# A change to a kernel

A Trainium2 kernel in raw Bass. Each change is traced through the code before it is run; then its result is given, and at the end why.

## The inputs

From the reference program:

~~~python
D_MODEL = 1024
BATCH = 1
SEQ = 128
DEPTH = 2
DEC_BATCH = 1
DEC_SEQ = 256
PAST_LEN = 128
GRID_W = 64
N_EVEN = (DEPTH + 1) // 2
N_ODD = DEPTH // 2
N_MOD = 6
EPS = 1e-6
SSD_HEADDIM = 64
SSD_HEADS = D_MODEL // SSD_HEADDIM
D_SSD = SSD_HEADS * SSD_HEADDIM
SSD_GROUPS = 4
SSD_STATE = 128
SSD_CHUNK = 128
CONV_W = 5
CONV_CH = D_SSD + 2 * SSD_GROUPS * SSD_STATE
D_SGU = D_MODEL
SGU_GROUPS = 4
SGU_GDIM = D_SGU // SGU_GROUPS
SGU_CHUNK = 128
IN_COLS = D_SSD + CONV_CH + 2 * SSD_HEADS + 2 * D_SGU
MLA_HEADS = 8
Q_RANK = 384
KV_RANK = 256
QK_NOPE = 128
QK_ROPE = 64
V_HEAD = 128
QK_DIM = QK_NOPE + QK_ROPE
ROPE_AXIS = QK_ROPE // 2
ROPE_THETA = 10000.0
Q_BLOCK = 128
D_FF = 2816
N_EXPERTS = 8
TOP_K = 2
MOE_BLOCK = 128
kernel_name = 'hybrid_ssd_sgu_mla_dit_step'
~~~

The reference program's inputs, by name, type and shape:

~~~text
x_prompt: float32 [1, 128, 1024]
x_sample: float32 [1, 256, 1024]
c: float32 [1, 1024]
state_ssm: float32 [1, 1, 2, 16, 64, 128]
cache_ckv: float32 [1, 1, 128, 256]
cache_kpe: float32 [1, 1, 128, 64]
c_ctx: float32 [1024]
w_mod: float32 [2, 1024, 6144]
b_mod: float32 [2, 6144]
w_in: float32 [1, 1024, 5152]
conv_w: float32 [1, 5, 2048]
conv_b: float32 [1, 2048]
dt_bias: float32 [1, 2, 16]
a_log: float32 [1, 2, 16]
d_skip: float32 [1, 16]
ssd_norm: float32 [1, 1024]
sgu_norm: float32 [1, 1024]
w_sp: float32 [1, 4, 128, 128]
b_sp: float32 [1, 4, 128]
w_out: float32 [1, 2048, 1024]
ffn_w_gate: float32 [1, 1024, 2816]
ffn_w_up: float32 [1, 1024, 2816]
ffn_w_down: float32 [1, 2816, 1024]
w_dq: float32 [1, 1024, 384]
q_a_norm: float32 [1, 384]
w_uq: float32 [1, 384, 1536]
w_dkv: float32 [1, 1024, 320]
kv_a_norm: float32 [1, 256]
w_ukv: float32 [1, 256, 2048]
q_norm: float32 [1, 192]
k_norm: float32 [1, 192]
w_o: float32 [1, 1024, 1024]
router: float32 [1, 1024, 8]
moe_w_gate: float32 [1, 8, 1024, 2816]
moe_w_up: float32 [1, 8, 1024, 2816]
moe_w_down: float32 [1, 8, 2816, 1024]
~~~

## The kernel

This version passes the check below. Parts that the changes do not touch are left out, as marked.

~~~python
from contextlib import ExitStack
import numpy as np
import concourse.bass as bass
from concourse import mybir
F32 = mybir.dt.float32
I32 = mybir.dt.int32
U32 = mybir.dt.uint32
ACT = mybir.ActivationFunctionType
ALU = mybir.AluOpType
AXX = mybir.AxisListType.X
P = 128
D = 1024
KT = D // P
NT = 3
# ... lines 15 to 40 left out
NPIECE, PGROUPS = 3, 4
# ... lines 42 to 78 left out
def hybrid_trunk(nc, x_prompt, x_sample, c, state_ssm, cache_ckv, cache_kpe, c_ctx, w_mod, b_mod,
# ... lines 80 to 84 left out
    with ctx:
# ... lines 86 to 97 left out
        beyond, before = CST[:, 4 * P:5 * P], CST[:, 5 * P:6 * P]
# ... lines 99 to 114 left out
        arena = sb("arena", [P, ARENA])
# ... lines 116 to 158 left out
        first_p = first_a.rearrange("p (b t) -> p b t", b=2)
        mid, ends = mid_a[:, 0:HTOK], mid_a[:, HTOK:]
        gate_up = gu_a.rearrange("p (s n) -> p s n", s=2)
        xsum = HTXN[:, KT * TOK:].rearrange("p (s k t) -> p s k t", s=4, k=4)
        ftmp = tmp_a.rearrange("p (b n) -> p b n", b=2)
        (v4_a, kt_a, kp_a, qt_a, qp_a, kq_a, ckvT_a, ckv_a, kpe_a, qaT_a) = lay(
            [KTILES * D, MH * 512, 4 * 512, MH * TOK, 4 * TOK, 2 * MH * QK, 2 * 512, KTILES * KVR, KTILES * ROPE, 3 * TOK])
        VV = v4_a.rearrange("p (k n) -> p k n", k=KTILES)
        kTn = kt_a.rearrange("p (h t) -> p h t", h=MH)
        kTr = kp_a.rearrange("p (h t) -> p h t", h=4)
        qTn = qt_a.rearrange("p (h t) -> p h t", h=MH)
        qTr = qp_a.rearrange("p (h t) -> p h t", h=4)
        kq_v = kq_a.rearrange("p (b n) -> p b n", b=2)
        KQN = kq_v[:, :, 0:D].rearrange("p b (h n) -> p b h n", h=MH)
        KQR = kq_v[:, :, D:].rearrange("p b (h n) -> p b h n", h=MH)
        ckvT = ckvT_a.rearrange("p (k t) -> p k t", k=2)
        ckv = ckv_a.rearrange("p (k n) -> p k n", k=KTILES)
        kpe = kpe_a.rearrange("p (k n) -> p k n", k=KTILES)
        qaT = qaT_a.rearrange("p (k t) -> p k t", k=3)
        xn_a = HTXN[:, KT * TOK:]
        qa = xn_a[:, 0:3 * QR].rearrange("p (t n) -> p t n", t=NT)
        junk = xn_a[:, 1152:1152 + MH * QK]
        rt = xn_a[:, 1152:1152 + 1024].rearrange("p (b h a m) -> p b h a m", b=4, h=MH, a=2)
        PR = kq_a[:, 0:4 * TOK].rearrange("p (b n) -> p b n", b=4)
        PT = [kq_a[:, 4 * TOK:4 * TOK + 896]] + [xn_a[:, 896 * n:896 * n + 896] for n in range(3)]
        OT = HT
# ... lines 185 to 190 stand in the diff
        early_y = XN
        yt = yt_a.rearrange("p (i g n) -> p i g n", i=NPIECE, g=PGROUPS)
        yx = xrow.rearrange("p (i g) n -> p i g n", i=NPIECE)
        slot_t = yt_a[:, D:D + PGROUPS * TOK].rearrange("p (g t) -> p g t", g=PGROUPS)
        gate_q = yt_a[:, D + PGROUPS * TOK:D + PGROUPS * TOK + 2 * QD].rearrange("p (s n) -> p s n", s=2)
        y_gated = [yt[:, 0], sgm[:, 1]]
        gate_by_token = sgm_a[:, 2 * D:2 * D + TOK]
        late_y = HTXN[:, 0:NT * D].rearrange("p (t d) -> p t d", t=NT)
        PS = yt_a[:, 0:NT * P].rearrange("p (t s) -> p t s", t=NT)
        ring_a = ring[:, :, :].rearrange("p s n -> p (s n)")
        mslot = ([arena[:, MOE_ARENA + n * MSLOT:MOE_ARENA + (n + 1) * MSLOT] for n in (2, 3, 4, 5, 0, 1)]
                 + [ring_a[:, n * MSLOT:(n + 1) * MSLOT] for n in range(RING * SLOT // MSLOT)])
        small = sb("small", [P, 8 * 96])
        dtx, dtu, dtw, dtv, dtA, csn, tot, ecs = (small[:, 96 * n:96 * (n + 1)] for n in range(8))
        den = dtw
        etot = dtv
        aexp, dtt = small2[:, 0:32], small2[:, 32:128]
        lg = small[:, 0:24].rearrange("p (t e) -> p t e", t=NT)
        top = small[:, 24:48].rearrange("p (t e) -> p t e", t=NT)
        idxf = small[:, 48:72].rearrange("p (t e) -> p t e", t=NT)
        oh1 = small[:, 96:120].rearrange("p (t e) -> p t e", t=NT)
        sel = small[:, 120:144].rearrange("p (t e) -> p t e", t=NT)
        limits = small[:, 72:72 + NW]
        over_128, fourth = small[:, 80:88], small[:, 88:96]
        rank = small[:, 144:171].rearrange("p (t e) -> p t e", t=NT)
        gpair = small[:, 208:220]
# ... lines 217 to 230 left out
        idxu = sb("idxu", [P, NT, 8], U32)
        idx = sb("idx", [P, 32], I32)
        dest_i, out_i, order_i, base_i = idx[:, 0:6], idx[:, 8:14], idx[:, 16:24], idx[:, 24:32]
        vtab = sb("vtab", [P, 1], I32)
        nmx, psum_ = stat[:, 112:136], stat[:, 136:160]
        BANK2 = [ctx.enter_context(nc.psum_tensor(f"banks{n}", [P, 1024], F32)) for n in range(BANKS // 2)]
        PSUM = [BANK2[b // 2][:, 512 * (b % 2):512 * (b % 2) + 512] for b in range(BANKS)]
        def sems(*names):
            return [sem(n) for n in names]
        ring_full = [sem(f"ring_full{s}") for s in range(RING)]
        mslot_full = [sem(f"mslot_full{s}") for s in range(MRING)]
        bank_full = [sem(f"bank_full{b}") for b in range(BANKS)]
        bank_free = [sem(f"bank_free{b}") for b in range(BANKS)]
        chunk_used, w_used = sems("chunk_used", "w_used")
        x_loaded, const_loaded, small_loaded, prow_loaded, wsp_loaded, st_loaded, cache_loaded = sems(
            "x_loaded", "const_loaded", "small_loaded", "prow_loaded", "wsp_loaded", "st_loaded", "cache_loaded")
        banks_zero, = sems("banks_zero")
        state_out, kv_out, y_out = sems("state_out", "kv_out", "y_out")
        dve_step, = sems("dve_step")
        sq_done, ms_ready, rt_ready = sems("sq_done", "ms_ready", "rt_ready")
        xn_ready, x_updated, mod_ready, sv_ready = sems("xn_ready", "x_updated", "mod_ready", "sv_ready")
        mod_half, svz_zero, svz_ready = sems("mod_half", "svz_zero", "svz_ready")
        raw_zero, conv_done, cv_ready, vn_ready = sems("raw_zero", "conv_done", "cv_ready", "vn_ready")
        dt_arg, dt_exp, dt_w, dt_ln, dt_ready, dta_ready = sems("dt_arg", "dt_exp", "dt_w", "dt_ln", "dt_ready", "dta_ready")
        cs_ready, end_ready, ex_ready = sems("cs_ready", "end_ready", "ex_ready")
        dtden_ready, xde_ready, st_upd = sems("dtden_ready", "xde_ready", "st_upd")
        y_begun, r_ready, rf_ready, cd_ready, wm_ready, y_ready, yn_ready = sems("y_begun", "r_ready", "rf_ready", "cd_ready", "wm_ready", "y_ready", "yn_ready")
# ... lines 258 to 264 stand in the diff
        dest_ready, out_ready, order_ready, x_filled = sems("dest_ready", "out_ready", "order_ready", "x_filled")
        xe_written, y_written = sems("xe_written", "y_written")
        early_loaded, late_loaded = sems("early0", "early1", "early2"), sems("late0", "late1", "late2")
        y_filled, = sems("y_filled")
        xrow_loaded = sem("xrow_loaded")
        MOD_ORDER = [0, 2, 1, 3]
        MOD_GROUP = {"scan": [(0, j) for j in range(4, 10)],
                     "ffn": [(0, 10), (0, 11)] + [(1, j) for j in range(5)],
                     "mla": [(1, j) for j in range(5, 12)]}
        MOD_READY = {(0, 2): 2, (0, 5): 3, (1, 2): 4, (1, 5): 4}
        SCAN_MODS = {0: 4, 1: 5, 2: 6, 4: 7, 6: 8, 8: 9}
        def kmaj(w):
            return w.rearrange("(k p) n -> p k n", p=P)
        chunks, where, released = [], {}, {}
        full_at = [0] * RING
        def chunk(label, *parts):
            s = len(chunks) % RING
            full_at[s] += 16 * len(parts)
            where[label] = (s, full_at[s])
            chunks.append((label, parts))
        def mod_chunk(layer, j):
            chunk(("mod", layer, j), (0, kmaj(w_mod[layer])[:, :, 512 * j:512 * j + 512]))
        def ff_chunks(label, wg, wu, wd):
            for j, (f0, n) in enumerate(GU):
                chunk((label, "gu", j), (0, kmaj(wg)[:, :, P * f0:P * (f0 + n)]),
                      (2048, kmaj(wu)[:, :, P * f0:P * (f0 + n)]))
# ... lines 291 to 344 left out
        def drained(label):
            b, n = place[label]
            return bank_free[b], n
# ... lines 348 to 407 left out
        def act_done(j, i, e):
            return act_ready, ACT_TURNS.index((j, i, e)) + 1
        def act_before(j, i, e):
            n = ACT_TURNS.index((j, i, e))
            same = [m for m in range(n) if ACT_TURNS[m][1] == i]
            return (act_ready, same[-1] + 1) if same else None
        def x_turned(i, e):
            return xe_ready, X_TURNS.index((i, e))
        TILES = [("k", 3), ("k", 0), ("k", 1), ("k", 2), ("q", 0), ("q", 1), ("q", 2)]
# ... lines 417 to 426 left out
        x_rows = nc.dram_tensor("expert_rows", [ROWS + TOK, D], F32, kind="Internal").ap()
        y_rows = nc.dram_tensor("expert_out", [ROWS + TOK, D], F32, kind="Internal").ap()
        block = ctx.enter_context(nc.Block())
        @block.tensor
        def _(pe):
# ... lines 432 to 453 left out
            def blocks(label, sources, ready=None, n=0):
# ... lines 455 to 458 left out
                for k, src in enumerate(sources):
                    last = tp(bank[:, k * P:(k + 1) * P], src, ident)
# ... lines 461 to 811 left out
            def expand(i):
                kind, t = TILES[i]
                if kind == "k":
# ... lines 815 to 844 left out
            for i in range(len(TILES)):
# ... lines 846 to 850 left out
                last_k = i + 1 < len(TILES) and TILES[i + 1][0] == "k" and all(kind == "q" for kind, _ in TILES[i + 2:])
# ... lines 852 to 904 left out
            def rows_again(t):
                for half in range(2):
                    blocks(("h2", t, half), [HT[:, 4 * half + k, t * P:(t + 1) * P] for k in range(4)])
            rows_again(0)
            pe.wait_ge(*drained("lg_lanes"))
            bank, full = fill("lg")
            for t in range(NT):
                last = mm(bank[:, 8 * t:8 * t + 8], lg_lanes[:, t * P:(t + 1) * P], pick[:, 0:NE], start=True, stop=True)
            last.then_inc(full, 1)
            rows_again(1)
            bank, full = fill("rank")
            keep_awake(bank, 3)
            pe.wait_ge(sel_ready, 1)
            tiles = sel.rearrange("p t e -> p (t e)")
            mm(bank[:, 0:24], before, tiles, start=True, stop=False)
            mm(bank[:, 24:48], ones, tiles, start=False, stop=False)
            mm(bank[:, 8:24], ones, tiles[:, 0:16], start=False, stop=False)
            mm(bank[:, 16:24], ones, tiles[:, 0:8], start=False, stop=True).then_inc(full, 1)
            rows_again(2)
            for t in range(2):
                pe.wait_ge(*drained(("h2", t, 0)))
                pe.wait_ge(*drained(("h2", t, 1)))
            pe.wait_ge(ps_ready, 1)
            for q in range(2):
                bank, full = fill(("ga0", q))
                for t in range(NT):
                    if q == 0 and t == 2:
# ... lines 932 to 938 stand in the diff
            for b in range(BANKS):
                moe_base[b] = fills[b]
            owed = [0]
            def moe_fill(label, e):
                b, n = MOE_AT[label, e]
                pe.wait_ge(bank_free[2 * b], moe_base[2 * b] + n - 1)
                if n == 1:
                    pe.wait_ge(bank_free[2 * b + 1], moe_base[2 * b + 1])
                return BANK2[b], bank_full[2 * b]
            def settle(ins):
                if owed[0]:
                    ins.then_inc(moe_used, owed[0])
                    owed[0] = 0
            def pieces_of(groups):
                return -(-groups // PGROUPS)
            def hidden(e, groups, kind, j, pieces, last_use=True, claim=True):
                banks = {i: moe_fill((kind, j, i), e) for i in pieces}
                here = [gi for gi in range(groups) if gi // PGROUPS in pieces]
                n = NJ[j]
                for kp in range(4):
                    pe.wait_ge(*moe_landed((kind, j, kp), e))
                    wt = moe_part((kind, j, kp), e, 4 * n)
                    for k in (2 * kp, 2 * kp + 1):
                        for gi in here:
                            bank, full = banks[gi // PGROUPS]
                            at = 256 * (gi % PGROUPS)
                            for q in range(4):
                                last = mm(bank[32 * q:32 * q + 32, at:at + n], xe[:, gi, k, :], wt[:, k % 2, q * n:(q + 1) * n],
                                          start=(k == 0 and gi % 2 == 0), stop=(k == KT - 1 and (gi % 2 == 1 or gi == groups - 1)))
                                if k == 0 and gi == here[0] and q == 0:
                                    settle(last)
                            if k == KT - 1 and (gi % PGROUPS == PGROUPS - 1 or gi == here[-1]):
# ... lines 971 to 973 left out
                    if kp == 1 and claim:
                        absent(e, groups, [(kind, j, i) for i in range(NP[e])])
# ... lines 976 to 1019 left out
            def rows_to_tokens(e, groups):
# ... lines 1021 to 1023 left out
                for t in range(NT):
                    pe.wait_ge(y_gated_ready, 1 if t == 0 else 2)
                    if t == 2:
                        pe.wait_ge(x_updated, 3 * NT + 4 * NT + 2)
                    for g in range(groups):
                        for q in range(4):
# ... lines 1030 to 1032 left out
                            if g == groups - 1 and q % 2 == 1:
                                last.then_inc(tokens_full, 1)
            def expert(e, groups):
# ... lines 1036 to 1040 left out
                for j in range(3):
                    if (e, j) == (0, 0):
                        hidden(e, groups, "g", 0, [0], count == 1, False)
                        hidden(e, groups, "u", 0, [0], count == 1, False)
                        if count > 1:
                            for i in range(1, count):
                                pe.wait_ge(*x_turned(i, 0))
                            for kind in ("g", "u"):
                                hidden(e, groups, kind, 0, list(range(1, count)))
                        else:
                            for kind in ("g", "u"):
                                absent(e, groups, [(kind, 0, i) for i in range(NP[e])])
                        continue
                    for kind in ("g", "u"):
                        hidden(e, groups, kind, j, list(range(count)))
# ... lines 1056 to 1092 left out
        def _(act):
# ... lines 1094 to 1097 left out
            def square_sum(label, col, src, junk_):
# ... lines 1099 to 1102 left out
                act_fn(junk_, src, ACT.Square, accum_out=root_at(label)[1][:, col:col + 1]).then_inc(sq_done, 1)
# ... lines 1104 to 1107 left out
            def evacuate(label, pairs):
                act.wait_ge(*filled(label))
                for out, src in pairs:
                    last = copy(out, src)
                last.then_inc(drained(label)[0], 1)
            def bank_of(label):
                return PSUM[place[label][0]]
            def mod_row(layer, j):
# ... lines 1116 to 1118 left out
                evacuate(("mr", layer, j), [(mrow[:, n % 2, :], bank_of(("mr", layer, j))[:, :])])
            def mod_group(name, before_it):
                act.wait_ge(*filled(before_it))
                evacuate(("mr", name), [(mrow[:, 0, :], bank_of(("mr", name))[:, :])])
# ... lines 1123 to 1136 left out
            def gates(n, sides=(0, 1)):
                for s in sides:
                    for half in range(2):
                        evacuate(("gb", n, s, half), [(GB[:, s, 512 * half:512 * half + 512], bank_of(("gb", n, s, half))[:, :])])
# ... lines 1141 to 1165 left out
            for out, src in ((dtb_r, dt_bias.rearrange("a d h -> a (d h)")), (alog_r, a_log.rearrange("a d h -> a (d h)")),
                             (dsk_r, d_skip), (qn_r, q_norm), (kn_r, k_norm), (kvn_r, kv_a_norm), (sgn_r, sgu_norm)):
                act.dma_start(out, src.to_broadcast([P, src.shape[1]])).then_inc(small_loaded, 16)
# ... lines 1169 to 1179 left out
            for ct in range(CCT):
# ... lines 1181 to 1183 left out
                evacuate(("xbc", ct, "p"), [(raw[:, ct % 4, PAD:PAD + P], b[:, 0:P]),
                                            (raw[:, ct % 4, 2 * PAD + P:2 * PAD + P + LAT], b[:, P:TOK])])
                if ct == 3:
                    evacuate("wsp", [(wspT[:, :, :].rearrange("p g t -> p (g t)"), bank_of("wsp")[:, :])])
                if ct == 11:
                    evacuate("dt_lanes", [(dt_lanes, bank_of("dt_lanes")[:, 0:TOK])])
# ... lines 1190 to 1199 left out
            for j in range(2):
                for t in range(NT):
                    evacuate((("v", j, "p"), t), [(V[:, t, 512 * j:512 * j + 512], bank_of((("v", j, "p"), t))[:, :])])
# ... lines 1203 to 1207 left out
            for j in range(2):
                for t in range(NT):
                    evacuate((("u", j, "p"), t), [(U[:, t, 512 * j:512 * j + 512], bank_of((("u", j, "p"), t))[:, :])])
            for t in range(NT):
                evacuate(("xs", t, 0), [(XS[:, t, 0:512], bank_of(("xs", t, 0))[:, :])])
                evacuate(("xs", t, 2), [(BT[:, t, :], bank_of(("xs", t, 2))[:, :])])
# ... lines 1214 to 1218 left out
            for d in range(2):
                for half in range(2):
                    evacuate(("st", d, half), [(stT[:, d, 512 * half:512 * half + 512], bank_of(("st", d, half))[:, :])])
# ... lines 1222 to 1227 left out
            for d in range(2):
                for half in range(2):
                    evacuate(("cst", d, half), [(cst[:, d, 4 * half:4 * half + 4, :].rearrange("p i n -> p (i n)"), bank_of(("cst", d, half))[:, :])])
# ... lines 1231 to 1261 left out
            for t in range(NT):
                for half in range(2):
                    label = ("yu", t, half)
                    evacuate(label, [(YT[:, 8 + 4 * half:12 + 4 * half, t * P:(t + 1) * P], bank_of(label)[:, :].rearrange("p (k t) -> p k t", k=4))])
# ... lines 1266 to 1297 left out
            def ckv_turned(t):
                evacuate(("ckvT", t), [(ckvT[:, :, t * P:(t + 1) * P], bank_of(("ckvT", t))[:, 0:2 * P].rearrange("p (k t) -> p k t", k=2))])
            def expanded(i):
                kind, t = TILES[i]
                if i >= 2:
                    act.wait_ge(*filled(("hT", i - 2, 2)))
                for j in range(4):
                    if kind == "k":
                        b = bank_of(("kv", t, j))[:, :].rearrange("p (h n) -> p h n", h=2)
                        evacuate(("kv", t, j), [(KQN[:, i % 2, 2 * j:2 * j + 2, :], b[:, :, 0:NOPE]),
                                                (VV[:, t, 256 * j:256 * j + 256].rearrange("p (h n) -> p h n", h=2), b[:, :, NOPE:])])
                    else:
                        b = bank_of(("q", t, j))[:, 0:384].rearrange("p (h n) -> p h n", h=2)
                        evacuate(("q", t, j), [(KQN[:, i % 2, 2 * j:2 * j + 2, :], b[:, :, 0:NOPE]),
                                               (KQR[:, i % 2, 2 * j:2 * j + 2, :], b[:, :, NOPE:])])
                if kind == "k":
# ... lines 1314 to 1319 left out
                for j in range(4):
                    act.wait_ge(*drained((kind if kind == "q" else "kv", t, j)))
# ... lines 1322 to 1327 left out
            def turned(i):
                kind, t = TILES[i]
                n_to, r_to = (kTn, kTr) if kind == "k" else (qTn, qTr)
                gain = 0 if kind == "k" else 1
# ... lines 1332 to 1339 left out
            for t in range(NT):
                evacuate(("dkv_p", t), [(ckv[:, t, :], bank_of(("dkv_p", t))[:, 0:KVR]), (kpe[:, t, :], bank_of(("dkv_p", t))[:, KVR:KVR + ROPE])])
# ... lines 1342 to 1345 left out
            for t in range(NT):
                evacuate(("dq_p", t), [(qa[:, t, :], bank_of(("dq_p", t))[:, 0:QR])])
# ... lines 1348 to 1363 left out
            mod_group("mla", ("mc", "ffn"))
            turned(len(TILES) - 1)
            def probs_turned(n):
                h, t = HEAD_TILES[n]
                b = bank_of(("pT", n))
                if t == 0:
                    pair = (PT[h % 4][:, 0:P], b[:, 0:P])
                else:
                    pair = (PT[h % 4][:, P:896].rearrange("p (k q) -> p k q", k=3)[:, :, (t - 1) * P:t * P],
                            b[:, 0:TOK].rearrange("p (k q) -> p k q", k=3))
                evacuate(("pT", n), [pair])
            for n, (h, t) in enumerate(HEAD_TILES):
                kn = P if t == 0 else TOK
                act.wait_ge(mx_ready, n + 1)
                if n >= 4:
                    act.wait_ge(*filled(("pT", n - 4)))
                act_fn(PR[:, n % 4, 0:kn], bank_of(("s", n))[:, 0:kn], ACT.Exp, bias=nmx[:, n:n + 1], scale=QK ** -0.5,
                       accum_out=psum_[:, n:n + 1]).then_inc(drained(("s", n))[0], 1)
                if n >= 2:
                    probs_turned(n - 2)
            probs_turned(len(HEAD_TILES) - 2)
            probs_turned(len(HEAD_TILES) - 1)
            gates(2)
            norm_squares(3)
            root(("n", 3), NT)
            gates(3, (0,))
# ... lines 1390 to 1396 stand in the diff
            act.wait_ge(ex8_arg, 1)
            act_fn(gpair[:, 0:3], gpair[:, 0:3], ACT.Exp).then_inc(ex8_ready, 1)
            def gated(j, i, e):
                act.wait_ge(*moe_filled(("g", j, i), e))
                if act_before(j, i, e):
                    act.wait_ge(*act_before(j, i, e))
                act_fn(sgm[:, i, 0:held(e, i), 0:NJ[j]], by_group(moe_banks_of(("g", j, i), e), held(e, i), NJ[j]),
                       ACT.Silu).then_inc(moe_drained(("g", j, i), e)[0], 1)
            for e in range(NE):
                for j in range(3):
                    for i in pieces_in_order(j, e):
                        gated(j, i, e)
                if e == LAST:
                    break
                if e % 2 == 1:
                    act.wait_ge(*x_turned(NP[e + 1] - 1, e + 1))
                elif e > 0:
                    act.wait_ge(y_written, 64 * (e - 1))
                for i in reversed(range(NP[e])):
                    act.wait_ge(*moe_filled(("y", i), e))
                    copy((yx if e % 2 else yt)[:, i, 0:held(e, i)], by_group(moe_banks_of(("y", i), e), held(e, i), QD)).then_inc(moe_drained(("y", i), e)[0], 1)
        @block.vector
        def _(dve):
            v = nc.vector
            steps = [0]
            def then(ins):
                steps[0] += 1
                ins.then_inc(dve_step, 1)
                dve.wait_ge(dve_step, steps[0])
            def note(ins):
                steps[0] += 1
                ins.then_inc(dve_step, 1)
                return steps[0]
            def bank_of(label):
                return PSUM[place[label][0]]
            def inverse_root(label, n, width):
                i, cols = root_at(label)
# ... lines 1434 to 1685 left out
            def combine(n):
                kind, p1 = n % 2, first_p[:, n % 2, :]
                out = gate_up[:, kind, :]
# ... lines 1689 to 1727 left out
            def head_norm(i):
                kind, t = TILES[i]
# ... lines 1730 to 1737 left out
                gain = kn_r if kind == "k" else qn_r
# ... lines 1739 to 1756 left out
            def turned(i):
                kind, t = TILES[i]
                n_to = kTn if kind == "k" else qTn
                label = ("hT", i, 1)
                dve.wait_ge(*filled(label))
                v.tensor_scalar(n_to[:, 4:8, t * P:(t + 1) * P], bank_of(label)[:, :].rearrange("p (k t) -> p k t", k=4),
                                gcol[:, 0:1] if kind == "k" else gcol[:, 1:2], None, ALU.mult).then_inc(drained(label)[0], 1)
# ... lines 1764 to 1800 left out
            head_out(MH - 2)
            head_out(MH - 1)
            for j, (n0, w_) in enumerate(WO_COLS):
                gated_update("wo", j, n0, w_, j == len(WO_COLS) - 1, 2)
            dve.wait_ge(x_updated, 3 * NT)
            normalise(3)
            modulated(3, 1, 3)
            dve.wait_ge(*filled("lg"))
            v.tensor_copy(lg, bank_of("lg")[:, 0:24].rearrange("p (t e) -> p t e", t=NT)).then_inc(drained("lg")[0], 1)
            dve.wait_ge(*drained("lg"))
            for t in range(NT):
                last = v.max(top[:, t, :], lg[:, t, :])
            then(last)
            for t in range(NT):
                last = v.max_index(idxu[:, t, :], top[:, t, :], lg[:, t, :])
            then(last)
            then(v.tensor_copy(idxf, idxu[:, :, :]))
            for t in range(NT):
                v.tensor_scalar(oh1[:, t, :], iota[:, 0:8], idxf[:, t, 0:1], None, ALU.is_equal)
                last = v.tensor_scalar(sel[:, t, :], iota[:, 0:8], idxf[:, t, 1:2], None, ALU.is_equal)
            then(last)
            v.tensor_tensor(sel, sel, oh1, ALU.add).then_inc(sel_ready, 1)
            v.memset(rank, -1.0)
            for n, w_ in enumerate(WIDTHS[:-1]):
                v.memset(limits[:, n:n + 1], float(w_))
            v.memset(key[:, 0:1], float(NE * ROWS))
# ... lines 1827 to 1833 stand in the diff
            v.tensor_reduce(cnt, bank_of("rank")[:, 24:48].rearrange("p (t e) -> p e t", t=NT), AXX, ALU.add).then_inc(drained("rank")[0], 1)
            then(v.tensor_scalar(rank[:, :, 0:8], rank[:, :, 0:8], -1.0, None, ALU.add))
            for t in range(NT):
# ... lines 1837 to 1843 stand in the diff
            def own(a):
                return a.unsqueeze(2).broadcast_to([P, NE, NE])
            then(v.scalar_tensor_tensor(key[:, 1:8], cnt[:, 1:8], float(NE), iota[:, 1:8], ALU.mult, ALU.subtract))
            then(v.tensor_tensor(versus, other(key), own(key), ALU.is_gt))
            then(v.tensor_reduce(beaten, versus, AXX, ALU.add))
            v.tensor_scalar(tmp8, beaten, -2.0, float(2 * NE - 1), ALU.mult, ALU.add)
            v.tensor_scalar(over_128[:, 1:8], cnt[:, 1:8], float(P), None, ALU.is_gt)
            then(v.tensor_scalar(fourth, beaten, 4.0, None, ALU.is_equal))
            v.scalar_tensor_tensor(place_at, beaten, 2.0, tmp8, ALU.mult, ALU.min)
            v.scalar_tensor_tensor(fourth, beaten, 6.0, fourth, ALU.is_equal, ALU.subtract)
            then(v.tensor_reduce(over_128[:, 0:1], over_128[:, 1:8], AXX, ALU.add))
            then(v.tensor_scalar(over_128[:, 0:1], over_128[:, 0:1], 3.5, 4.0, ALU.is_gt, ALU.mult))
            then(v.scalar_tensor_tensor(place_at, fourth, over_128[:, 0:1], place_at, ALU.mult, ALU.add))
            then(v.tensor_tensor(among, other(place_at), own(iota[:, 0:8]), ALU.is_equal))
            then(v.tensor_tensor(versus, among, other(cnt), ALU.mult))
            then(v.tensor_reduce(cnt_at, versus, AXX, ALU.add))
            then(v.tensor_tensor(versus[:, :, 0:NW], cnt_at.unsqueeze(2).broadcast_to([P, NE, NW]),
                                 limits.unsqueeze(1).broadcast_to([P, NE, NW]), ALU.is_gt))
            then(v.tensor_reduce(vsum, versus[:, :, 0:NW], AXX, ALU.add))
            then(v.tensor_tensor(tmp8, vsum, pow8, ALU.mult))
            then(v.tensor_reduce(packed, tmp8, AXX, ALU.add))
            v.tensor_copy(vtab[:, :], packed).then_inc(route_ready, 1)
            then(v.tensor_tensor(versus, other(place_at), own(place_at), ALU.is_lt))
            then(v.tensor_tensor(versus, versus, other(cnt), ALU.mult))
            then(v.tensor_reduce(base, versus, AXX, ALU.add))
            then(v.tensor_tensor(rank_at, rank[:, :, 0:8], base.unsqueeze(1).broadcast_to([P, NT, NE]), ALU.add))
# ... lines 1870 to 1874 left out
            v.tensor_copy(dest_i, small[:, 256:262]).then_inc(dest_ready, 1)
# ... lines 1876 to 1879 left out
            v.tensor_copy(xe[:, 0:PGROUPS, 4:8, :].rearrange("p g k t -> p k g t"),
                          bank_of(("ga0", 1))[:, :].rearrange("p (k g t) -> p k g t", k=4, g=PGROUPS)).then_inc(drained(("ga0", 1))[0], 1)
            then(v.tensor_tensor(versus, among, other(iota[:, 0:8]), ALU.mult))
            then(v.tensor_reduce(turn_of, versus, AXX, ALU.add))
            v.tensor_copy(order_i, turn_of).then_inc(order_ready, 1)
            dve.wait_ge(ex8_ready, 1)
            then(v.tensor_scalar(gpair[:, 3:6], gpair[:, 0:3], 1.0, None, ALU.add))
            then(v.reciprocal(gpair[:, 3:6], gpair[:, 3:6]))
            then(v.tensor_tensor(gpair[:, 6:9], gpair[:, 0:3], gpair[:, 3:6], ALU.mult))
            then(v.tensor_tensor(early, dest[:, 0, :], dest[:, 1, :], ALU.min))
            then(v.tensor_tensor(late, dest[:, 0, :], dest[:, 1, :], ALU.max))
            then(v.tensor_tensor(sooner, dest[:, 0, :], dest[:, 1, :], ALU.is_lt))
            then(v.tensor_scalar(later, sooner, -1.0, 1.0, ALU.mult, ALU.add))
            then(v.tensor_tensor(ge, sooner, gpair[:, 3:6], ALU.mult))
            then(v.tensor_tensor(gtmp, later, gpair[:, 6:9], ALU.mult))
            then(v.tensor_tensor(ge, ge, gtmp, ALU.add))
            then(v.tensor_tensor(gl, later, gpair[:, 3:6], ALU.mult))
            then(v.tensor_tensor(gtmp, sooner, gpair[:, 6:9], ALU.mult))
            then(v.tensor_tensor(gl, gl, gtmp, ALU.add))
            then(v.tensor_copy(early_late[:, 0:3], early))
            then(v.tensor_scalar(gtmp, late, base_at[:, 7:8], NOROW, ALU.is_ge, ALU.mult))
            then(v.tensor_tensor(early_late[:, 3:6], late, gtmp, ALU.add))
            then(v.tensor_scalar(gtmp, late, base_at[:, 7:8], None, ALU.is_lt))
            then(v.tensor_tensor(gl_before, gl, gtmp, ALU.mult))
            then(v.tensor_scalar(last_slot, late, base_at[:, 7:8], None, ALU.subtract))
            v.tensor_copy(out_i, early_late).then_inc(out_ready, 1)
# ... lines 1906 to 1912 stand in the diff
                for half in range(2):
                    dve.wait_ge(*drained(("gb", 3, s, half)))
            def product(j, i, e):
                dve.wait_ge(*moe_drained(("g", j, i), e))
                dve.wait_ge(*moe_filled(("u", j, i), e))
                a = sgm[:, i, 0:held(e, i), 0:NJ[j]]
                v.tensor_tensor(a, a, by_group(moe_banks_of(("u", j, i), e), held(e, i), NJ[j]), ALU.mult).then_inc(moe_drained(("u", j, i), e)[0], 1)
                dve.wait_ge(*moe_drained(("u", j, i), e))
                if e > 0 and (j, i) == (0, pieces_in_order(0, e)[0]):
                    for n in range(NP[e - 1]):
                        dve.wait_ge(*moe_filled(("y", n), e - 1))
                c = NJ[j] // 32
                v.transpose(act_a[:, act_at(j, i):act_at(j, i) + 32 * c * held(e, i)].rearrange("p (g c t) -> p g c t", g=held(e, i), c=c),
                            a.rearrange("p g (r c) -> p g c r", c=c)).then_inc(act_ready, 1)
            def add_rows(y, gates, t):
                for h in range(2):
                    g = GB[:, 0 if t == 0 else 1, 512 * h:512 * h + 512]
                    o, x = y[:, t, 512 * h:512 * h + 512], X[:, t, 512 * h:512 * h + 512]
                    then(v.scalar_tensor_tensor(o, o, gates[:, t:t + 1], g, ALU.mult, ALU.mult))
                    v.tensor_tensor(x, x, o, ALU.add).then_inc(x_updated, 1)
            for e in range(NE):
                for j in range(3):
                    for i in pieces_in_order(j, e):
                        product(j, i, e)
                    if e == LAST:
                        dve.wait_ge(early_loaded[j], 16)
# ... lines 1939 to 1956 left out
            for s in range(2):
                v.tensor_tensor(y_gated[s], by_group(moe_banks_of(("y", 0), LAST), PGROUPS, QD),
                                gate_q[:, s, :].unsqueeze(1).broadcast_to([P, PGROUPS, QD]), ALU.mult).then_inc(y_gated_ready, 1)
            dve.wait_ge(x_updated, 3 * NT + 4 * NT)
            for t in range(NT):
                for h in range(2):
                    dve.wait_ge(tokens_full, 2 * t + h + 1)
# ... lines 1964 to 1967 left out
        def _(pool):
            g_ = nc.gpsimd
# ... lines 1970 to 1973 left out
            def dt_a_steps(i):
                t, g = TURNS[i]
                a = dtA.rearrange("p (t d h) -> p t d h", t=NT, d=2)[:, t, :, HPG * g:HPG * g + HPG]
                g_.tensor_tensor(steps_of[i % 2].rearrange("p (d h l) -> p d h l", d=2, h=HPG),
                                 CST[:, P:3 * P].rearrange("p (d l) -> p d l", d=2).unsqueeze(2).broadcast_to([P, 2, HPG, P]),
                                 a.unsqueeze(3).broadcast_to([P, 2, HPG, P]), ALU.mult).then_inc(r_ready, 1)
            def dt_a_backward(i):
# ... lines 1981 to 1983 left out
                g_.tensor_tensor(steps_of[i % 2][:, 512:1024].rearrange("p (h l) -> p h l", h=HPG),
                                 lower.unsqueeze(1).broadcast_to([P, HPG, P]),
                                 a.unsqueeze(2).broadcast_to([P, HPG, P]), ALU.mult).then_inc(r_ready, 1)
            def x_dt_decay(t, d):
                o = 32 * t + 16 * d
                g_.tensor_tensor(by_head(W[:, d, :]), by_head(XS[:, t, :]), over(den[:, o:o + 16]), ALU.mult).then_inc(xde_ready, 1)
            pool.wait_ge(dta_ready, 1)
            pool.wait_ge(vn_ready, NT)
            dt_a_steps(0)
            pool.wait_ge(*filled(("mc", 0, MOD_ORDER[3])))
            dt_a_steps(1)
            for t in range(NT):
                pool.wait_ge(*drained(("xs", t, 0)))
                pool.wait_ge(*drained(("xs", t, 1)))
            pool.wait_ge(ex_ready, 2)
            g_.tensor_tensor(den, den, dtt, ALU.mult).then_inc(dtden_ready, 1)
            pool.wait_ge(dtden_ready, 1)
            pool.wait_ge(*filled(("st", 1, 1)))
            x_dt_decay(0, 0)
            x_dt_decay(0, 1)
            pool.wait_ge(*filled(("cst", 0, 1)))
            x_dt_decay(1, 0)
            pool.wait_ge(*filled(("cst", 1, 1)))
            x_dt_decay(2, 1)
            for i in range(2, len(TURNS)):
                dt_a_backward(i)
            def at_row(n):
                return bass.IndirectOffsetOnAxis(ap=idx[:, n:n + 1], axis=0)
# ... lines 2012 to 2021 stand in the diff
            pool.wait_ge(out_ready, 1)
            pool.wait_ge(*x_turned(0, LAST))
            pool.wait_ge(y_written, 64 * LAST)
            for t in range(NT):
                gather_out(early_y, t, 0, early_loaded[t])
            pool.wait_ge(*moe_filled(("u", 2, 0), LAST))
            for t in range(NT):
                gather_out(late_y, t, 1, late_loaded[t])
        @block.sync
        def _(sp):
            def load(n):
                label, parts = chunks[n]
                s = n % RING
                if n >= RING:
                    sp.wait_ge(*released[chunks[n - RING][0]])
                for at, src in parts:
                    k, w = src.shape[1], src.shape[2]
                    sp.dma_start(ring[:, s, at:at + k * w].rearrange("p (k n) -> p k n", k=k), src).then_inc(ring_full[s], 16)
            load(0)
            sp.dma_start(X[:, 0, :], x_prompt[0]).then_inc(x_loaded, 16)
            sp.dma_start(X[:, 1:3, :], x_sample[0].rearrange("(t p) d -> p t d", p=P)).then_inc(x_loaded, 16)
            for n in range(1, RING + 2):
                load(n)
            sp.dma_start(praw[:, 2:6, :], w_sp[0].rearrange("g t s -> t g s")).then_inc(wsp_loaded, 16)
            first_v = [l for l, _ in chunks].index(("v", 0))
            for n in range(RING + 2, first_v):
# ... lines 2048 to 2055 left out
            mid_scan = [l for l, _ in chunks].index(("mod", 0, 7))
            for n in range(first_v, mid_scan):
                load(n)
            for d in range(2):
                sp.wait_ge(*drained(("cst", d, 0)))
                sp.wait_ge(*drained(("cst", d, 1)))
                sp.dma_start(new_state[0, 0, d].rearrange("(i hh) q n -> (hh q) i n", hh=2), cst[:, d, :, :]).then_inc(state_out, 16)
            first_mla = [l for l, _ in chunks].index(("mod", 1, 5))
            second_uq = [l for l, _ in chunks].index(("uq", 1))
            for n in range(mid_scan, first_mla):
                load(n)
            sp.dma_start(ckv[:, 3, :], cache_ckv[0, 0]).then_inc(cache_loaded, 16)
            sp.dma_start(kpe[:, 3, :], cache_kpe[0, 0]).then_inc(cache_loaded, 16)
            for n in range(first_mla, second_uq):
                load(n)
            sp.wait_ge(ckv_ready, 3)
            sp.dma_start(new_ckv[0, 0], ckv[:, 0, :]).then_inc(kv_out, 16)
            sp.dma_start(new_kpe[0, 0], kpe[:, 0, :]).then_inc(kv_out, 16)
            for n in range(second_uq, STATIC):
                load(n)
            turn_at = [0]
            def moe_load(n):
                p, (kind, j, hk) = n // PER, MOE_CHUNKS[n % PER]
                e = turn_at[p]
                rows_, width = (NJ[j] // 32 * P, D) if kind == "d" else (D, 4 * NJ[j])
                if kind == "d":
# ... lines 2082 to 2088 stand in the diff
            sp.wait_ge(kv_out, 32)
            for n in range(4):
                moe_load(n)
            sp.wait_ge(*filled(("pT", len(HEAD_TILES) - 1)))
            for n in range(4, ARENA_SLOTS):
                moe_load(n)
            for n in range(ARENA_SLOTS, MRING):
                if n % 2 == 0:
                    sp.wait_ge(*released[chunks[STATIC - RING + (n - ARENA_SLOTS) // 2][0]])
                moe_load(n)
            sp.wait_ge(x_filled, 32)
            sp.wait_ge(y_filled, 64)
            sp.wait_ge(xe_written, 16 * 2 * NT)
            for q in range(2):
                sp.wait_ge(*filled(("ga0", q)))
            def quarter(rows, at, groups, q):
                return rows[bass.ds(at, 32 * groups), QD * q:QD * q + QD].rearrange("(g t) n -> t g n", t=32)
            for q in range(4):
                sp.dma_start(xrow[32 * q:32 * q + 32, PGROUPS:MOST[0], :],
                             x_rows[PGROUPS * 32:MOST[0] * 32, QD * q:QD * q + QD].rearrange("(g t) n -> t g n", t=32)).then_inc(xrow_loaded, 16)
            sp.wait_ge(order_ready, 2)
            base_of = [0]
            for p in range(1, NE):
                turn_at.append(sp.value_load(order_i[0:1, p:p + 1], min_val=0, max_val=NE - 1))
                base_of.append(sp.value_load(base_i[0:1, p:p + 1], min_val=0, max_val=ROWS))
            def write_rows(e):
# ... lines 2115 to 2118 left out
                y = xrow if e % 2 else yt_a.rearrange("p (g n) -> p g n", g=NGROUP)
                for q in range(4):
                    sp.dma_start(quarter(y_rows, base_of[e], MOST[e], q), y[32 * q:32 * q + 32, 0:MOST[e], :]).then_inc(y_written, 16)
            def read_rows(e):
                sp.wait_ge(*x_turned(NP[e - 1] - 1, e - 1))
                for q in range(4):
                    sp.dma_start(xrow[32 * q:32 * q + 32, 0:MOST[e], :], quarter(x_rows, base_of[e], MOST[e], q)).then_inc(xrow_loaded, 16)
# ... lines 2126 to 2157 left out
def kernel(**inputs):
# ... lines 2159 to 2164 left out
    for name in _INS:
        a = _np.ascontiguousarray(inputs[name])
        arrays[f"in_{name}_dram"] = a
        args.append(nc.dram_tensor(f"in_{name}_dram", a.shape, _mybir.dt.from_np(a.dtype), kind="ExternalInput").ap())
    for i, (shape, dtype) in enumerate(_OUTS):
        dt = _mybir.dt.from_np(_np.dtype(dtype))
        args.append(nc.dram_tensor(f"out_{i}_dram", shape, dt, kind="ExternalOutput").ap())
# ... lines 2172 to 2174 left out
~~~

## The check

Each version is built for the chip and then run in the instruction-level simulator with its race detector on. The run must end, and the outputs must be finite and agree with the reference within bounds. A version can fail by a data race, a semaphore race, a deadlock, NaN or inf, wrong values, a read of memory that it has not written, or a refusal by the build. The simulator fills memory that was never written with NaN and refuses most reads of bytes that still belong to an earlier tile. The race detector takes semaphore waits and drains, with what follows from them, as order. Queue order serves between TensorE's matmuls and transposes, except in the row-tile case below; on another engine it does not order a compute instruction's write after an earlier compute instruction's read, whatever the distance. It also counts as data races, when nothing orders them, two engines on one PSUM bank and 32-partition quadrant, reads included; two matmuls from different row tiles of one tiling mode into one bank and quadrant; and two Pool instructions in which different Q7 cores both read or both write the same 16 partitions, the cores being counted from each operand's start partition. A wait on an engine's compute instruction covers its earlier compute instructions. Most reads of SBUF or PSUM bytes last written under another tensor's name are refused, padding included.

## Change 1, to the kernel above

~~~diff
--- before.py
+++ after.py
@@ -185,6 +185,7 @@
         (act_a, sgm_a, yt_a) = lay([FT * TOK, NPIECE * D, NPIECE * D])
         sgm = sgm_a.rearrange("p (i g n) -> p i g n", i=NPIECE, g=PGROUPS)
         H2 = XN
+        H2N = sgm_a.rearrange("p (t d) -> p t d", t=NT)
         lg_lanes = act_a[:, 0:TOK]
         xe = HTXN[:, 0:KT * TOK].rearrange("p (g k t) -> p g k t", g=NGROUP, k=KT)
         xrow = HTXN[:, KT * TOK:].rearrange("p (g d) -> p g d", g=NGROUP)
@@ -258,7 +259,8 @@
         qa_ready, ckv_ready, kq_ready, kpe_ready = sems("qa_ready", "ckv_ready", "kq_ready", "kpe_ready")
         wsum_ready, xsum_ready, first_ready, silu_ready, hidden_ready = sems(
             "wsum_ready", "xsum_ready", "first_ready", "silu_ready", "hidden_ready")
-        act_ready, xe_ready, y_gated_ready, tokens_full = sems("act_ready", "xe_ready", "y_gated_ready", "tokens_full")
+        act_ready, xe_ready, y_gated_ready, tokens_full, quarters_ready = sems(
+            "act_ready", "xe_ready", "y_gated_ready", "tokens_full", "quarters_ready")
         mx_ready, pr_ready = sems("mx_ready", "pr_ready")
         ex8_arg, ex8_ready, sel_ready, route_ready = sems("ex8_arg", "ex8_ready", "sel_ready", "route_ready")
         ps_ready, moe_used = sems("ps_ready", "moe_used")
@@ -932,7 +934,7 @@
                         pe.wait_ge(*drained(("h2", 2, 0)))
                         pe.wait_ge(*drained(("h2", 2, 1)))
                     for k in range(4):
-                        last = mm(bank[:, k * P:(k + 1) * P], H2[:, t, :].rearrange("p (m c) -> p c m", c=KT)[:, 4 * q + k, :], PS[:, t, :],
+                        last = mm(bank[:, k * P:(k + 1) * P], H2N[:, t, (4 * q + k) * P:(4 * q + k + 1) * P], PS[:, t, :],
                                   start=(t == 0 and k == 0), stop=(t == NT - 1 and k == 3))
                 last.then_inc(full, 1)
             gate_rows(1, 5, 3, (1,))
@@ -1390,7 +1392,7 @@
             modulated(3, 1, 3)
             evacuate("lg_lanes", [(lg_lanes, bank_of("lg_lanes")[:, 0:TOK])])
             for t in range(NT):
-                evacuate(("h2", t, 0), [(H2[:, t, 0:512], bank_of(("h2", t, 0))[:, :])])
+                evacuate(("h2", t, 0), [(H2N[:, t, 0:512], bank_of(("h2", t, 0))[:, :])])
             evacuate(("ga0", 0), [(xe[:, 0:PGROUPS, 0:4, :].rearrange("p g k t -> p k g t"),
                                    bank_of(("ga0", 0))[:, :].rearrange("p (k g t) -> p k g t", k=4, g=PGROUPS))])
             gates(3, (1,))
@@ -1827,7 +1829,7 @@
             v.tensor_tensor(gpair[:, 0:3], top[:, :, 1], top[:, :, 0], ALU.subtract).then_inc(ex8_arg, 1)
             for t in range(2):
                 dve.wait_ge(*filled(("h2", t, 1)))
-                v.tensor_copy(H2[:, t, 512:1024], bank_of(("h2", t, 1))[:, :]).then_inc(drained(("h2", t, 1))[0], 1)
+                v.tensor_copy(H2N[:, t, 512:1024], bank_of(("h2", t, 1))[:, :]).then_inc(drained(("h2", t, 1))[0], 1)
             dve.wait_ge(ex8_arg, 1)
             dve.wait_ge(*filled("rank"))
             then(v.scalar_tensor_tensor(rank[:, :, 0:8], bank_of("rank")[:, 0:24].rearrange("p (t e) -> p t e", t=NT), 1.0, sel, ALU.add, ALU.mult))
@@ -1837,7 +1839,7 @@
                 last = v.tensor_scalar(PS[:, t, :], iota, rank[:, t, 0:1], None, ALU.is_equal)
             last.then_inc(ps_ready, 1)
             dve.wait_ge(*filled(("h2", 2, 1)))
-            v.tensor_copy(H2[:, 2, 512:1024], bank_of(("h2", 2, 1))[:, :]).then_inc(drained(("h2", 2, 1))[0], 1)
+            v.tensor_copy(H2N[:, 2, 512:1024], bank_of(("h2", 2, 1))[:, :]).then_inc(drained(("h2", 2, 1))[0], 1)
             dve.wait_ge(*drained("rank"))
             def other(a):
                 return a.unsqueeze(1).broadcast_to([P, NE, NE])
@@ -1906,7 +1908,7 @@
             def turn_rows(i, e):
                 dve.wait_ge(xrow_loaded, 64 * (e + 1))
                 here = slice(PGROUPS * i, PGROUPS * i + held(e, i))
-                v.transpose(xe[:, here, :, :], xrow[:, here, :].rearrange("p g (r c) -> p g c r", c=KT)).then_inc(xe_ready, 1)
+                v.transpose(xe[:, here, :, :], xrow[:, here, :].rearrange("p g (c r) -> p g c r", c=KT)).then_inc(xe_ready, 1)
             for i in (1, 2):
                 turn_rows(i, 0)
             for s in range(2):
@@ -2012,10 +2014,14 @@
             def gather_out(to, t, n, loaded):
                 g_.indirect_dma_start(to[:, t, :], None, y_rows[0:ROWS], at_row(8 + 3 * n + t),
                                       bounds_check=ROWS - 1, oob_is_err=False).then_inc(loaded, 16)
-            pool.wait_ge(dest_ready, 1)
             for t in range(NT):
                 pool.wait_ge(*drained(("h2", t, 0)))
                 pool.wait_ge(*drained(("h2", t, 1)))
+                g_.tensor_copy(H2[:, t, :].rearrange("p (q c r) -> p c q r", q=4, c=KT),
+                               H2N[:, t, :].rearrange("p (c q r) -> p c q r", c=KT, q=4)).then_inc(quarters_ready, 1)
+            pool.wait_ge(dest_ready, 1)
+            for t in range(NT):
+                pool.wait_ge(quarters_ready, t + 1)
                 for k in range(2):
                     g_.indirect_dma_start(x_rows, at_row(3 * k + t), H2[:, t, :], None,
                                           bounds_check=ROWS - 1, oob_is_err=False).then_inc(xe_written, 16)
@@ -2082,7 +2088,7 @@
                     src = moe_w_down[0, bass.ds(e, 1), 1024 * j:1024 * j + rows_, :]
                 else:
                     src = (moe_w_gate if kind == "g" else moe_w_up)[0, bass.ds(e, 1), :, 1024 * j:1024 * j + width]
-                src = src.rearrange("a (p c) n -> p (a c) n", p=P)[:, 2 * hk:2 * hk + 2, :]
+                src = src.rearrange("a (p c) n -> p (a c) n" if kind == "d" else "a (c p) n -> p (a c) n", p=P)[:, 2 * hk:2 * hk + 2, :]
                 sp.dma_start(mslot[n % MRING][:, 0:2 * width].rearrange("p (k n) -> p k n", k=2), src).then_inc(mslot_full[n % MRING], 16)
             sp.wait_ge(kq_ready, len(TILES))
             sp.wait_ge(*drained(("mc", "mla")))
~~~

### Trace

1. The hunks in order.
- Views: new `H2N`, `sgm_a` seen as [P, 3, 1024] in `arena`. `H2` stays on `XN`.
- Semaphores: `quarters_ready` is added.
- PE "ga0": the stationary operand becomes `H2N[:, t, (4q+k)*128 : +128]`, in place of a stride-8 view of `H2`.
- ACT: `("h2", t, 0)` is evacuated into `H2N[:, t, 0:512]`.
- DVE, two hunks: `("h2", t, 1)` goes into `H2N[:, t, 512:1024]`.
- `turn_rows`: a row quarter is read as `(c r)`, no longer `(r c)`.
- Pool: three `tensor_copy` from `H2N` to `H2`, each incrementing `quarters_ready`. The `dest_ready` wait moves below them, and each scatter waits `t + 1`.
- SP: gate and up weights are read as `(c p)`. Down weights keep `(p c)`.

2. Is channel order still consistent on the direct path? `blocks` puts the transpose of `HT[:, 4*half + k, ...]` at bank columns 128k, so `H2N` column 128c + p is HT chunk c, partition p, which is channel 128c + p by the `kmaj` convention. "ga0" with q=1, k=2 takes columns 768..895, so `xe[p, g, 6, slot]` is channel 768 + p. The gate weight at `[p, c=6]` under `(c p)` is row 128*6 + p = 768 + p. They agree. For kp=3, `hk`=3 takes c = 6, 7, matching `for k in (2 * kp, 2 * kp + 1)`.

3. And on the path through DRAM? The Pool copy writes H2 column 256q + 32c + r from H2N column 128c + 32q + r. A load of quarter q puts columns 256q..256q+255 on partitions 32q..32q+31. `turn_rows` takes column 32c + r of a quarter to `xe[32q + r, g, c, t]`, which is channel 128c + 32q + r = 128c + p. Middle case q=2, c=3, r=5: H2 column 613, channel 453 = 384 + 69, and p = 64 + 5 = 69. Values agree. The y rows and the down weights concern output columns and hidden rows, which this reordering does not touch.

4. Are the new operands legal? The Pool copy has both operands in SBUF, 128 partitions from dim 0, and three free dims (8, 4, 32). Each core handles the same 16 partitions for source and destination. The matmul operand is a contiguous 128-column slice. The weight source remains [128, 2, width] with a contiguous last dim; D_FF = 2816 columns split at 1024 give widths 1024, 1024 and 768. Nothing is refused on these grounds.

5. Who used the `sgm_a` bytes before H2N? The MLA layout gives `v4_a` 4096, `kt_a` 4096, `kp_a` 2048 and `qt_a` 3072 columns. If `lay` starts at zero and FT is 22, `act_a` ends at 8448 and `sgm_a` spans 8448..11519, over most of `kTr` and part of `qTn`. Those were read by PE score matmuls. ACT's write waits `filled(("h2", t, 0))` and DVE's waits `filled(("h2", t, 1))`, both incremented by later PE instructions. The old readers are covered.

6. Are H2N reads behind their writes? Pool waits `drained(("h2", t, 0))` and `drained(("h2", t, 1))` for each t. PE waits the same pairs for t = 0, 1 before ga0 and for t = 2 at `q == 0 and t == 2`. Both readers see completed data, under the name `arena`.

7. Is Pool's write of H2 ordered after old uses of XN? H2 holds bytes earlier used by normalised rows and `PT[1..3]`. The "h2" fills come after the PE transposes that made HT, and HT is what those fills read. The drained waits carry that order to Pool. The scatters wait `quarters_ready` 1, 2, 3, so each DMA reads finished columns. SP's xrow loads wait `xe_written, 16 * 2 * NT` = 96, all six scatters, before overwriting.

8. What next overwrites H2N, and does it wait for every reader? H2N[:, 0] is `sgm_a[:, 0:1024]`. The first expert's gate piece writes `sgm[:, 0, 0:held(0, 0), 0:NJ[0]]`, up to four groups of 256: the same 1024 columns. That write is ACT's `gated(0, 0, 0)`, whose leading wait is `moe_filled(("g", 0, 0), 0)`. Its readers are PE in ga0 and Pool in the copy for t = 0. PE's reads close: the gate fill is a later TensorE instruction than ga0, and its increment covers the earlier ones.

9. Does anything close the Pool read? `quarters_ready` is new, and its only wait is `pool.wait_ge(quarters_ready, t + 1)` on Pool itself. From there the chain runs scatters, `xe_written`, SP, `xrow_loaded`, `turn_rows(1, 0)`, `xe_ready`. Where does it first reach PE? In `expert`, at (e, j) = (0, 0), `hidden(e, groups, "g", 0, [0], count == 1, False)` and the "u" one are issued first, and only then `pe.wait_ge(*x_turned(i, 0))` for i >= 1. Piece 0 takes its `xe` from ga0, which ACT and DVE evacuate, so it needs no DRAM rows.

10. Could another wait bring in Pool? `moe_fill` waits `bank_free`, incremented by ACT and DVE evacuations; Pool cannot touch PSUM. `moe_landed` waits weight DMAs; SP issues slots up to `MRING` before its `xe_written` wait. The sizes of the ring are left out, but the chunks for ("g", 0) head the order needed by a piece that must start early. `route_ready` and `ps_ready` are DVE increments whose printed predecessors wait on PE, ACT and DVE. On ACT, between the h2 evacuations and `gated`, the printed waits are fills, gates and `ex8_arg`, with `act_before` returning None at the first turn of piece 0. DVE's `turn_rows` does follow Pool's work, but `gated(0, 0, 0)` does not wait on `xe_ready`. Lines 1036 to 1040 of `expert` are left out and could hold a wait; the printed special case for piece 0 would lose its purpose if they waited for the rows.

11. So Pool's copy for t = 0 and ACT's Silu write share `sgm_a[:, 0:1024]` with no order. In time the copy probably finishes first, since it begins once the first h2 tile is drained. The detector goes by waits, so that timing gives no order. The Trainium skill's overview page says that engines are independent and need a semaphore between them.

12. Pieces 1 and 2? `sgm[:, 1]` and `sgm[:, 2]` lie over H2N[:, 1] and H2N[:, 2]. Their fills follow `x_turned(i, 0)`, hence xrow loads, `xe_written` at 96 and all three copies. Those are ordered when several pieces run, and the DVE product of piece 0 also stands behind `turn_rows` on its queue. With several pieces, only piece 0's gate write is exposed.

13. Deadlock? The copies need only h2 drains, and neither those nor `dest_ready`, which comes from DVE, depend on later Pool work. No cycle appears.

14. Weighing: layouts, shapes and values agree on both paths, and old users of the region are covered. The one fault is the anti-dependence on H2N[:, 0]: Pool's `tensor_copy` read against ACT's first `sgm` write. It is present on every schedule as a missing order. The forecast is a data race; the remaining doubt is an unseen wait in left-out lines.

Verdict before the run: it fails with a data race (chance of passing: 14 in 100).

### Result

The version failed with a data race.

~~~text
RaceCondition: Single-core race (core 0)
WRITE(arena) without proper synchronization with prior op READ(arena) which is Pool instruction #23, but this WRITE is only synchronized with Pool instructions through #22.
Prior Instruction I-66071 :  PL TensorCopy wait:S[bank_free0]>=54 out=[dt.float32@HTXN_set+3072:[[6144, 128], [32, 8], [256, 4], [1, 32]]] in=[dt.float32@arena_set+8448:[[26880, 128], [1, 1024]]]  update:S[quarters_ready]++1
Current Instruction I-63686 : ACT Activation wait:S[bank_full0]>=56 out=[dt.float32@arena_set+8448:[[26880, 128], [1, 1024]]] in=[dt.float32@banks0_set:[[1024, 128], [1, 1024]], 0, 1, 0] func=ActivationFunctionType.Silu  update:S[bank_free0]++1
~~~

## Trying a fix

Steps 8 to 11 found this. Pool #23, `TensorCopy`, reads `arena_set+8448`, 1024 columns, the bytes of `H2N[:, 0]`; ACT's Silu write is ordered only through #22. A repair can put the copies before `gated(0, 0, 0)`; waiting on ACT for `quarters_ready` does so without holding up PE.

~~~diff
--- before.py
+++ after.py
@@ -1399,4 +1399,5 @@
             act.wait_ge(ex8_arg, 1)
             act_fn(gpair[:, 0:3], gpair[:, 0:3], ACT.Exp).then_inc(ex8_ready, 1)
+            act.wait_ge(quarters_ready, NT)
             def gated(j, i, e):
                 act.wait_ge(*moe_filled(("g", j, i), e))
~~~

The count of NT is reached only when all three Pool copies have completed, so every ACT write to `sgm` follows every Pool read of `H2N`. The copies need only h2 drains, all issued on ACT before this wait and on DVE before it waits for `ex8_ready`, so no cycle should arise. All increments are counted, which leaves no semaphore race. The remaining risk is a second conflict that this first message hid, such as one resting on left-out lines; it weighs little. Chance of passing: 88 in 100.

The patched version passed the check.

The run confirms that ACT's wait orders its gate writes behind Pool's copies and that no further fault shows; the patched version was not run on a chip. It cures the fault. For the reported race only the copy for t = 0 must come before the first Silu; at `NT` that Silu also waits for the copies for t = 1 and 2. "without holding up PE" holds only for a direct wait: `moe_fill` has PE wait on `bank_free`, which ACT's Silu increments.

## Why change 1 failed

A write over bytes that another engine read earlier in the program needs an order, by semaphore waits or drains, from that read to the write; the check's text and the Trainium skill's overview page, on independent engines, both give this rule. Before the change the h2 rows lay in `XN`, and in the printed code Pool's instructions after the h2 drains read nothing in `sgm_a`. A chip has the same hazard: a late copy would scatter Silu values as token rows. Whether the two would overlap there was not run.

The trace in hindsight. The forecast was right. Steps 8 to 11 decided it, and they hold. The offset 8448 = 22 * 384 confirms step 5's assumed layout. Step 10 rested on left-out lines of `expert` and on a guess about the ring; the message settles that no wait there reaches Pool #23. Step 11's "probably finishes first" is a timing guess, not run. Step 12 holds its order for pieces 1 and 2 only "when several pieces run"; for `count == 1` the first expert's absent pieces go through `absent`, whose body is not printed, so that branch stays open. The `NT` of the patched version covers it too.

To carry over. When a buffer is moved onto a region that a later phase reuses, list every reader and follow the order, by semaphore waits, drains or a queue that the check counts, from each one to the region's next writer, first trips that take a shortcut included.
